# A change to a kernel

A Trainium2 kernel in raw Bass. Each change is traced through the code before it is run; then its result is given, and at the end why.

## The inputs

From the reference program:

~~~python
D_MODEL = 1024
BATCH = 1
SEQ = 512
DEPTH = 1
MIX_WIDTH = D_MODEL
S5_WIDTH = D_MODEL // 4
S5_GROUP_DIM = 16
S5_GROUPS = S5_WIDTH // S5_GROUP_DIM
S5_STATE = 64
SSD_INNER = MIX_WIDTH - S5_WIDTH
SSD_HEAD_DIM = 64
SSD_HEADS = SSD_INNER // SSD_HEAD_DIM
SSD_GROUPS = 4
SSD_HPG = SSD_HEADS // SSD_GROUPS
SSD_STATE = 128
SSD_CONV = 4
SSD_CHUNK = 128
SSD_CONV_DIM = SSD_INNER + 2 * SSD_GROUPS * SSD_STATE
IN_COLS = S5_WIDTH + SSD_INNER + SSD_CONV_DIM + SSD_HEADS
MEM_LEN = 256
XA_HEADS = 4
XA_HEAD_DIM = D_MODEL // XA_HEADS
D_FF = 256 * ((8 * D_MODEL // 3 + 255) // 256)
FFN_CONV = 3
NORM_EPS = 1e-6
CHUNK = 64
Q_BLOCK = 128
MIX_WIDTH_2 = D_MODEL
HG_WIDTH = MIX_WIDTH_2 // 2
HG_HEADS = 4
HG_DK = HG_WIDTH // HG_HEADS
FOX_WIDTH = MIX_WIDTH_2 - HG_WIDTH
FOX_HEADS = 8
FOX_DH = FOX_WIDTH // FOX_HEADS
IN_COLS_2 = 4 * HG_WIDTH + 3 * FOX_WIDTH + FOX_HEADS
N_EXPERT_GROUPS = 4
EXPERTS_PER_GROUP = 4
N_EXPERTS = N_EXPERT_GROUPS * EXPERTS_PER_GROUP
def setup_inputs(seed=0):
    out = dict(first_inputs(seed))
    for name, value in second_inputs(seed + 1).items():
        if name != "x":
            out[name + "_2"] = value
    return out
def setup_inputs(seed=0):
    import zlib
    import numpy as np
    out = dict(_drawn_inputs(seed))
    spreads = {}
    factors = {'s5_lambda_re': 8.0,
     's5_b_re': 3.371,
     's5_b_im': 2.96,
     's5_c_re': 4.027,
     's5_c_im': 2.936,
     'ssd_d': 3.092,
     'xa_norm_w': 6.327,
     'mem_norm_w': 5.215,
     'ffn_norm_w': 2.782,
     'ffn_conv_b': 4.276,
     'hg_norm_2': 4.115,
     'fox_norm_2': 3.467,
     'ffn_norm_2': 2.912,
     'b_group_2': 2.969,
     'b_expert_2': 6.669,
     'final_norm_2': 2.729}
    for name, (base, spread) in spreads.items():
        noise = np.random.default_rng([zlib.crc32(name.encode()), seed]).standard_normal(out[name].shape)
        drawn = base * np.exp(spread * noise) if base else spread * noise
        out[name] = __import__('jax').numpy.asarray(drawn.astype(out[name].dtype))
    for name, factor in factors.items():
        out[name] = (out[name] * factor).astype(out[name].dtype)
    return out
~~~

## The kernel

This version passes the check below. Parts that the changes do not touch are left out, as marked.

~~~python
from collections import namedtuple
import numpy as np
import concourse.bass as bass
from concourse import mybir
F32, F32R, I32 = mybir.dt.float32, mybir.dt.float32r, mybir.dt.int32
ALU, ACT, AX = mybir.AluOpType, mybir.ActivationFunctionType, mybir.AxisListType
P = 128
D = 1024
DB = D // P
T = 512
TT = T // P
MEM = 256
EPS = 1e-6
S5_W, SSD_W, STATE, SSD_H, SSD_G, HD = 256, 768, 128, 12, 4, 64
HPG = SSD_H // SSD_G
XBC_B = (SSD_W + 2 * SSD_G * STATE) // P
XA_H = 4
STEPS = 4
LANES = P // STEPS
TILES = S5_W // LANES
CHUNKS = T // STEPS
# ... lines 22 to 32 left out
Signals = namedtuple("Signals", """
    params rows x0 x1 x_again mem wglu router norm_row zeroed row_stored x_load0 x_load1 stored0 stored1 back0 back1 back2 back3 out
    w_load0 w_load1 w_load2 w_hi w_lo gemm o_hi o_lo evac_a evac_v
    consts m_sq m_sum m_rs m_mul m_hi m_lo n_sq n_add n_sum n_rs n_mul n_hi n_lo n_fin
    s5_act s5_dve s5_pow s5_turn s5_bt s5_tab s5_bu s5_steps s5_rot s5_c s5_skip s5_gelu s5_glu s5_sig s5_gate
    tap0 conv silu dt_turn dt_out
# ... lines 39 to 51 left out
        self.engine, self.sem, self.n = engine, sem, 0
# ... lines 53 to 58 left out
COLS = {}
def _cols():
    at = 0
    for name, n in (("mix_norm", DB), ("xa_norm", DB), ("mem_norm", DB), ("ffn_norm", DB), ("final_norm", DB),
                    ("attn_norm2", DB), ("ffn_norm2", DB), ("ssd_cw", XBC_B * 4), ("ssd_cb", XBC_B), ("ssd_norm", 6),
                    ("ssd_d", 6), ("s5_d", 2), ("ffn_cw", FB * 3), ("ffn_cb", FB), ("hg_l0", 4), ("hg_l1", 4),
                    ("hg_norm", 1), ("fox_norm", 1), ("s5_lr", 8), ("s5_li", 8), ("s5_ldt", 8),
                    ("s5_br", 128), ("s5_bi", 128), ("s5_cr", 128), ("s5_ci", 128)):
        COLS[name] = (at, at + n)
        at += n
    return at
# ... lines 70 to 76 stand in the diff
          ("hq", 2, "vv"), ("hf", 2, "vv"), ("f", 1, "v"), ("hv", 2, "aaaa"), ("fqa", 1, "vv"), ("fka", 1, "vv"),
          ("hg", 2, "vv"), ("fva", 1, "aaaa"), ("fqb", 1, "vv"), ("fkb", 1, "vv"), ("fvb", 1, "aaaa"), ("w_out2", 4, "vv")]
SLOT0, BLOCK0, FINAL_BLOCK, EMPTIED = {}, {}, [], []
for _name, _slots, _by in STREAM:
    SLOT0[_name], BLOCK0[_name] = len(FINAL_BLOCK), len(EMPTIED)
    for _ in range(_slots):
# ... lines 83 to 86 left out
NORMS = ("mix", "ssd", "xa", "ffn", "final")
NORM = {n: i for i, n in enumerate(NORMS)}
NORM_BLOCKS = {"mix": DB, "ssd": 6, "xa": DB, "ffn": DB, "mem": DB}
def counted(**n):
# ... lines 91 to 94 left out
    return dict(out, mem=0)
N_SQ = counted(mix=DB, ssd=6, xa=DB, ffn=DB)
N_ADD = counted(ssd=5, xa=7, ffn=7)
N_MUL = counted(mix=DB, ssd=6)
N_HI = counted(mix=DB, ssd=6, xa=DB, ffn=DB)
OUT = {"s5": 0, "at": 2, "ff": 2 + DB, "sp": 2 + DB + FB}
NormSignals = namedtuple("NormSignals", "sq sum rs mul hi lo")
SLOT_SIZE = {"dt": DB * P, "f": DB * FX_H, "up0": 2 * DB * P, "up1": 2 * DB * P, "dn0": HB * P, "dn1": HB * P}
SIZES = [SLOT_SIZE.get(name, SLOT) for name, slots, by in STREAM for _ in range(slots)]
SLOT_AT = [P * NCOLS + P * sum(SIZES[:g]) for g in range(SLOTS)]
EXPERTS_AT = P * NCOLS + P * sum(SIZES)
def columns(w, c0, cols, step=256):
    v = w.reshape(DB, P, -1).transpose(1, 0, 2)
# ... lines 108 to 114 stand in the diff
    up = a["ffn_w_up"][0].reshape(DB, P, 2, FF).transpose(1, 2, 0, 3)
    dn = a["ffn_w_down"][0].reshape(FB, P, D).transpose(1, 0, 2)
    for half in range(2):
        s += [up[:, :, :, b * P:b * P + P] for b in range(half * HB, half * HB + HB)]
        s += [dn[:, half * HB:half * HB + HB, o * P:o * P + P] for o in range(DB)]
    w = a["w_in_2"][0]
    s += columns(w, 0, 1024) + columns(w, 3584, FX_H, FX_H) + columns(w, 1024, 512)
    for at, n in ((2048, 256), (2560, 256), (1536, 512), (3072, 256), (2304, 256), (2816, 256), (3328, 256)):
        s += columns(w, at, n)
    return s + columns(a["w_out_2"][0], 0, D)
def expert_arrays(a):
    for e in range(E):
        for n in ("w_gate_2", "w_up_2"):
            w = a[n][0, e].reshape(DB, P, EH).transpose(1, 0, 2)
            yield w[:, 0:4]
            yield w[:, 4:8]
        w = a["w_down_2"][0, e].reshape(EH // P, P, D).transpose(1, 0, 2)
        yield w[:, :, 0:512]
        yield w[:, :, 512:D]
# ... lines 134 to 146 left out
class Core:
    def __init__(self, nc, ins, out, dram):
# ... lines 149 to 151 left out
        self.token_norm = NormSignals(s.n_sq, s.n_sum, s.n_rs, s.n_mul, s.n_hi, s.n_lo)
        self.memory_norm = NormSignals(s.m_sq, s.m_sum, s.m_rs, s.m_mul, s.m_hi, s.m_lo)
        self.w_load = (s.w_load0, s.w_load1, s.w_load2)
        self.bank = [nc.alloc_psum_tensor(f"bank{i}", [P, 512], F32) for i in range(8)]
# ... lines 156 to 164 left out
        self.hi, self.lo = m("h_hi", [P, DB, T], F32R), m("h_lo", [P, DB, T], F32R)
# ... lines 166 to 175 left out
        self.dtr = m("dtr", [P, TT, SSD_H])
        m.line()
        xbc_at = m.at
        self.xbc, self.sz = m("xbc", [P, XBC_B, T]), m("sz", [P, 6, T])
        kv_at = m.at
        self.kt, self.vtm = m("kt", [P, DB, MEM]), m("vtm", [P, 2, D])
        free = m.at
        self.sm = m("sm", [P, 6, TT, SSD_H])
        inner = m.at
        self.wglu, self.tmp, self.u = m("wglu", [P, 2, 256]), m("s5t", [P, 2, T]), m("u", [P, 2, T])
        self.sc, self.bt, self.cb = m("s5sc", [P, 15, 8]), m("bt", [P, 2, TILES, P]), m("cb", [P, 2, STEPS + 1, TILES, LANES])
        self.pw, self.mag = m("pw", [P, 9, 2, 8]), m("mag", [P, STEPS, 8])
        self.lam, self.fl = m("lam", [P, 2, STEPS + 1, 8]), m("fl", [P, 2, STEPS, 8])
# ... lines 189 to 195 stand in the diff
        self.bd = Memory(nc, x_at)("bd", [P, 2, TILES, STEPS, LANES])
        m = Memory(nc, inner)
        self.lm, self.ce = m("lm", [P, 2, TT, P]), m("ce", [P, 2, TT, P])
        self.S, self.xdt, self.btm = m("S", [P, TT - 1, SSD_W]), m("xdt", [P, TT, SSD_W]), m("btm", [P, TT, T])
        self.ident_r, self.later = m("ident_r", [P, P], F32R), m("later", [P, P], F32R)
        self.cbt = self.xbc[:, 6:10, :].rearrange("p g (t l) -> p g t l", t=TT)
# ... lines 202 to 204 left out
        self.row_of, self.head_of = x("row_of", [P, SSD_H], F32R), x("head_of", [P, SSD_H])
# ... lines 206 to 209 left out
        self.sq0 = self.xbc[:, 0:DB, :]
        m = Memory(nc, kv_at)
        self.msq, self.mt = m("msq", [P, DB, MEM]), m("mt", [P, DB, MEM])
        m = Memory(nc, h_at)
        m.at += DB * T * 2
        self.mhi = m("m_hi", [P, DB, MEM], F32R)
        m.at += DB * T * 2
        self.mlo = m("m_lo", [P, DB, MEM], F32R)
# ... lines 218 to 222 left out
        self.pa, self.st, self.asc = m("pa", [P, 3, MEM]), m("stt", [P, 2, 3]), m("asc", [P, 3, TT])
# ... lines 224 to 299 left out
    def norm(self, name):
        return self.memory_norm if name == "mem" else self.token_norm
# ... lines 302 to 315 left out
    A, s, size = k.nc.scalar, k.s, SIZES[g]
# ... lines 317 to 321 left out
    V, s, size = k.nc.vector, k.s, SIZES[g]
# ... lines 323 to 325 left out
    A, s, n = k.nc.scalar, k.s, SIZES[g] // 2
# ... lines 327 to 337 left out
    V, s, n = k.nc.vector, k.s, SIZES[g] // 2
# ... lines 339 to 348 left out
def act_split_to(k, g):
    while k.act_slot <= min(g, SLOTS - 1):
        act_split(k, k.act_slot)
        k.act_slot += 1
def dve_split_to(k, g):
    while k.dve_slot <= min(g, SLOTS - 1):
        dve_split(k, k.dve_slot)
        k.dve_slot += 1
def pe_block_start(k, i, g):
    PE, s = k.nc.tensor, k.s
# ... lines 359 to 362 left out
SLOT_BLOCKS = {n: len(by) for n, _, by in STREAM}
def pe_fm(k, stage, slot, j, hi, lo, ready=None, width=T, at=None, cols=256, parts=DB, first=0, stop=None, off=0, after=None):
    PE, s = k.nc.tensor, k.s
    g, i = SLOT0[stage] + slot, BLOCK0[stage] + slot * SLOT_BLOCKS[stage] + j
    at = j * P if at is None else at
    stop = parts if stop is None else stop
    if first == 0:
        pe_block_start(k, i, g)
    ps = k.bank[i % 4][:, 0:width]
    for c in range(first, stop):
        if ready is not None and c >= off:
            PE.wait_ge(k.norm(ready).lo, N_HI[ready] + c - off + 1)
        if after is not None:
            PE.wait_ge(s.o_lo, OUT[after] + c + 1)
        wh, wl = k.w(g, c * cols + at, P)
        PE.matmul(ps, wh, hi[:, c, 0:width], start=c == 0, stop=False)
        PE.matmul(ps, wh, lo[:, c, 0:width], start=False, stop=False)
        m = PE.matmul(ps, wl, hi[:, c, 0:width], start=False, stop=c == parts - 1)
    if stop == parts:
        m.then_inc(s.gemm, 1)
def pe_tm(k, stage, slot, t, blocks, hi, lo, ready=None, first=0, stop=DB):
    PE, s = k.nc.tensor, k.s
    g, i = SLOT0[stage] + slot, BLOCK0[stage] + slot * blocks + t
# ... lines 386 to 388 left out
    for c in range(first, stop):
        if ready is not None:
            PE.wait_ge(k.norm(ready).lo, N_HI[ready] + c + 1)
        wh, wl = k.w(g, c * 256, 256)
        xh, xl = hi[:, c, t * P:t * P + P], lo[:, c, t * P:t * P + P]
        PE.matmul(ps, xh, wh, start=c == 0, stop=False)
        PE.matmul(ps, xl, wh, start=False, stop=False)
# ... lines 396 to 398 left out
def act_empty(k, i, out, func=ACT.Copy, **kw):
    A, s = k.nc.scalar, k.s
    A.wait_ge(s.gemm, i + 1)
    return A.activation(out, k.bank[i % 4][:, 0:out.shape[-1]], func, **kw).then_inc(s.evac_a, 1)
# ... lines 403 to 405 left out
    V, s = k.nc.vector, k.s
# ... lines 407 to 411 left out
    PE, s = k.nc.tensor, k.s
    PE.wait_ge(s.n_add, N_ADD[name] + NORM_BLOCKS[name] - 1)
    PE.matmul(k.bank[bank][:, 0:width], k.ones[:, :], sq[:, 0, 0:width], start=True, stop=True).then_inc(k.norm(name).sum, 1)
def pe_norm_sum_all(k, name, sq, width, bank):
    PE = k.nc.tensor
    n = NORM_BLOCKS[name]
    for b in range(n):
        PE.wait_ge(k.norm(name).sq, N_SQ[name] + b + 1)
        m = PE.matmul(k.bank[bank][:, 0:width], k.ones[:, :], sq[:, b, 0:width], start=b == 0, stop=b == n - 1)
    m.then_inc(k.norm(name).sum, 1)
def act_norm_root(k, name, rs, ps, count):
    A = k.nc.scalar
    A.wait_ge(k.norm(name).sum, NORM.get(name, 0) + 1)
    k.a(A.activation(rs, ps, ACT.Ln, bias=k.eps[:, 0:1], scale=1.0 / count))
    k.a.own()
    A.activation(rs, rs, ACT.Exp, scale=-0.5).then_inc(k.norm(name).rs, 1)
def act_norm_hi(k, name, sq, hi, off, b, width):
    A, s = k.nc.scalar, k.norm(name)
    A.wait_ge(s.mul, N_MUL[name] + b + 1)
    A.activation(hi[:, off + b, 0:width], sq[:, b, 0:width], ACT.Copy).then_inc(s.hi, 1)
def dve_norm_lo(k, name, sq, hi, lo, off, b, width):
    V, s = k.nc.vector, k.norm(name)
    V.wait_ge(s.hi, N_HI[name] + b + 1)
    V.tensor_tensor(lo[:, off + b, 0:width], sq[:, b, 0:width], hi[:, off + b, 0:width].bitcast(F32), ALU.subtract).then_inc(s.lo, 1)
def dve_norm_split(k, name, src, gain, sq, rs, hi, lo, off, blocks, width, slot=None):
    V, s = k.nc.vector, k.norm(name)
# ... lines 438 to 445 left out
def act_residual(k, stage, blk, norm, gain):
    A, s = k.nc.scalar, k.s
    A.wait_ge(s.evac_v, EMPTIED[BLOCK0[stage] + blk][1])
# ... lines 449 to 451 left out
    V, s = k.nc.vector, k.s
# ... lines 453 to 455 left out
    V, s = k.nc.vector, k.s
# ... lines 457 to 480 left out
def pe_turn(k, out, in_):
    n = in_.shape[0]
    return k.nc.tensor.transpose(out, in_, k.ident[0:n, 0:n])
def act_log1p_exp_neg(k, x, e1, u, d, sem_in, n_in, sem_out, n_out):
    A = k.nc.scalar
# ... lines 486 to 489 left out
    A, a = k.nc.scalar, k.a
# ... lines 491 to 493 left out
    A.activation(e1, e1, ACT.Exp, scale=-1.0).then_inc(sem_out, 1)
# ... lines 495 to 498 left out
    V, v = k.nc.vector, k.v
# ... lines 500 to 506 left out
    V, v = k.nc.vector, k.v
# ... lines 508 to 516 left out
    A, s = k.nc.scalar, k.s
# ... lines 518 to 525 left out
    A, s = k.nc.scalar, k.s
# ... lines 527 to 529 left out
    A.activation(r, th, ACT.Sin, scale=0.5).then_inc(s.s5_act, 1)
def dve_s5_angle(k):
    V, v, s = k.nc.vector, k.v, k.s
# ... lines 533 to 553 left out
    V, v, s = k.nc.vector, k.v, k.s
# ... lines 555 to 571 left out
    V, v, s = k.nc.vector, k.v, k.s
# ... lines 573 to 624 left out
    for part, (x, y, op) in enumerate(((br, bi, ALU.subtract), (bi, br, ALU.add))):
# ... lines 626 to 636 left out
def dve_s5_outputs(k):
    V, v, s = k.nc.vector, k.v, k.s
    cr, ci = (k.col(n, 0, 128).rearrange("p (t c) -> p t c", t=8) for n in ("s5_cr", "s5_ci"))
    of_lane = lambda x: x.rearrange("p e (t o) -> p e t o", o=1).broadcast_to([P, STEPS, 8, 16])
    of_power = lambda x: x.rearrange("p (o t) c -> p o t c", o=1).broadcast_to([P, STEPS, 8, 16])
    w1, w2 = (k.tmp[:, i, :].rearrange("p (e t c) -> p e t c", t=8, e=STEPS) for i in range(2))
    re, im = (k.lam[:, i, 1:STEPS + 1, :] for i in range(2))
    V.wait_ge(s.s5_dve, 3)
    for part, (x, y) in enumerate(((cr, ci), (ci, cr))):
        v.own()
        v(V.tensor_tensor(w1, of_lane(re), of_power(x), ALU.mult))
        v(V.tensor_tensor(w2, of_lane(im), of_power(y), ALU.mult))
        v.own()
        for g2 in range(2):
            r0, c0 = 64 * g2, 16 * g2
            rows, sign = slice(r0, r0 + 64), (1.0, -1.0)[part]
            flat_ = lambda w: w[rows, :, :, :].rearrange("p e t c -> p (e t) c")
            v(V.tensor_scalar(k.cb[rows, part, 0, :, c0:c0 + 16], x[rows, :, :], sign, None, ALU.mult))
            out = k.cb[rows, part, 1:STEPS + 1, :, c0:c0 + 16].rearrange("p e t c -> p (e t) c")
            m = V.scalar_tensor_tensor(out, flat_(w1), sign, flat_(w2), ALU.mult, ALU.subtract)
            if part == 1 and g2 == 1:
                m.then_inc(s.s5_dve, 1)
            else:
                v(m)
def act_s5_bt(k):
    A, s = k.nc.scalar, k.s
    for n in range(4):
        A.wait_ge(s.s5_turn, n + 1)
        out = k.bt[:, n // 2, 4 * (n % 2):4 * (n % 2) + 4, :].rearrange("p t c -> p (t c)")
        A.activation(out, k.bank[4 + n][:, :], ACT.Copy).then_inc(s.s5_bt, 1)
def act_s5_steps(k, lanes):
    A, s = k.nc.scalar, k.s
    A.wait_ge(s.evac_a, EMPTIED[BLOCK0["u"] + 1][1])
# ... lines 670 to 675 left out
def act_s5_lags(k):
    A, s = k.nc.scalar, k.s
    A.wait_ge(s.s5_tab, 1)
    for h in range(2):
        A.wait_ge(s.s5_turn, 5 + h)
        lags = k.bank[5 + h][0:LANES, :].rearrange("p (t c) -> p t c", c=P)
        for e in range(STEPS):
            n = LANES * (e + 1)
            A.activation(k.lags[LANES * e:LANES * e + LANES, 4 * h:4 * h + 4, P - n:P], lags[:, :, 0:n], ACT.Copy).then_inc(s.s5_bt, 1)
def pe_s5_matrices(k):
    PE, s = k.nc.tensor, k.s
    PE.wait_ge(s.s5_dve, 3)
    for n in range(4):
        for t in range(4):
            m = pe_turn(k, k.bank[4 + n][:, t * P:t * P + P], k.bd[:, n // 2, 4 * (n % 2) + t, :, :].rearrange("p e c -> p (e c)"))
        m.then_inc(s.s5_turn, 1)
def pe_s5_lags(k):
    PE, s = k.nc.tensor, k.s
    PE.wait_ge(s.s5_dve, 4)
    for h in range(2):
        for t in range(4):
            n = 4 * h + t
            for part in range(2):
                m = PE.matmul(k.bank[5 + h][0:LANES, t * P:t * P + P].rearrange("p (e c) -> p e c", e=STEPS), k.bd[:, part, n, 0, :],
                              k.cb[:, part, 0:STEPS, n, :], start=part == 0, stop=part == 1)
        m.then_inc(s.s5_turn, 1)
def s5_double(k, engine, step, p):
# ... lines 703 to 705 left out
    lc, ls, hc, hs = k.ec[:, :, 0:n], k.es[:, :, 0:n], k.ec[:, :, n:2 * n], k.es[:, :, n:2 * n]
# ... lines 707 to 713 left out
def pool_s5_tables(k):
    G, g, s = k.nc.gpsimd, k.g, k.s
    g(G.memset(k.ec[:, :, 0:1], 1.0))
    g(G.memset(k.es[:, :, 0:1], 0.0))
# ... lines 718 to 732 left out
def pe_s5_in(k, h):
    PE, s = k.nc.tensor, k.s
    PE.wait_ge(s.s5_steps, 4 * STEPS)
    if h:
        PE.wait_ge(s.s5_rot, 4)
    else:
        PE.wait_ge(s.dt_out, 1)
        PE.wait_ge(s.s5_bt, 4 + 2 * STEPS)
    for part in range(2):
        for t in range(4):
            n = 4 * h + t
            m = PE.matmul(k.bank[4 + part][:, t * P:t * P + P], k.bt[:, part, n, :], k.steps[:, n, :], start=True, stop=True)
        m.then_inc(s.s5_bu, 1)
def s5_products(k):
    t = k.tmp[:, :, :].rearrange("p i (t c) -> p i t c", c=CHUNKS)
    return k.gg[:, 0, :, :], k.gg[:, 1, :, :], t[:, 0, :, :], t[:, 1, :, :]
def pe_s5_out(k, h):
    PE, s = k.nc.tensor, k.s
    y = k.bank[6 + h][:, :].rearrange("p (c i) -> p c i", i=STEPS)
    if h:
        PE.wait_ge(s.m_rs, 1)
    for i in range(STEPS):
        for t in range(4):
            r0, n = LANES * t, 4 * h + t
            PE.matmul(y[r0:r0 + LANES, :, i], k.lags[:, n, LANES * i:LANES * i + LANES], k.steps[:, n, :], start=i == 0, stop=False,
                      tile_position=(0, r0), skip_group_check=True)
    for x, product in enumerate(s5_products(k)):
        PE.wait_ge(s.s5_rot, 4 * h + x + 1)
        for i in range(STEPS):
            for t in range(4):
                r0, n = LANES * t, 4 * h + t
                m = PE.matmul(y[r0:r0 + LANES, 1:CHUNKS, i], k.cb[:, x // 2, 1 + i, n, :], product[:, t, 0:CHUNKS - 1], start=False, stop=x == 3,
                              tile_position=(0, r0), skip_group_check=True)
    m.then_inc(s.s5_c, 1)
def dve_s5_step(k, h):
    V, v, s = k.nc.vector, k.v, k.s
    ec, es = (x[:, 4 * h:4 * h + 4, :] for x in (k.ec, k.es))
    re, im = (k.bank[4 + part][:, :].rearrange("p (t c) -> p t c", c=CHUNKS) for part in range(2))
    bu = k.bu[:, 0, :, :], k.bu[:, 1, :, :]
    g0, g1, t0, t1 = s5_products(k)
    V.wait_ge(s.s5_bu, 2 * h + 2)
    V.wait_ge(s.s5_tab, 2)
    v.own()
    if h:
        V.wait_ge(s.s5_c, h)
    v(V.tensor_tensor(g0, re, ec, ALU.mult))
# ... lines 779 to 795 stand in the diff
    V.tensor_tensor(t0, bu[1], ec, ALU.mult).then_inc(s.s5_rot, 1)
    V.tensor_tensor(t1, bu[0], es, ALU.mult).then_inc(s.s5_rot, 1)
def dve_s5_skip(k, h):
    V, s = k.nc.vector, k.s
# ... lines 800 to 802 left out
    A, s = k.nc.scalar, k.s
    A.wait_ge(s.s5_skip, h + 1)
    A.activation(k.u[:, h, :], k.u[:, h, :], ACT.Gelu_apprx_tanh).then_inc(s.s5_gelu, 1)
def act_s5_glu(k):
    A, s = k.nc.scalar, k.s
# ... lines 808 to 810 left out
    for j in range(2):
        A.wait_ge(s.s5_gate, j + 1)
        A.activation(k.hi[:, j, :], k.tmp[:, j, :], ACT.Copy).then_inc(s.o_hi, 1)
def pe_s5_glu(k, h):
    PE, s = k.nc.tensor, k.s
# ... lines 816 to 823 left out
    V, s = k.nc.vector, k.s
# ... lines 825 to 827 left out
def dve_s5_lo(k):
    V, s = k.nc.vector, k.s
    for j in range(2):
        V.wait_ge(s.o_hi, OUT["s5"] + j + 1)
        V.tensor_tensor(k.lo[:, j, :], k.tmp[:, j, :], k.hi[:, j, :].bitcast(F32), ALU.subtract).then_inc(s.o_lo, 1)
def dve_taps(k, pad, taps, w, out, sem):
    V, v = k.nc.vector, k.v
# ... lines 835 to 843 left out
def in_slot(part, n):
    if part == "x":
        return ("xa", n) if n < 3 else (("xb", "xc", "xd", "xe")[n - 3], 0)
    return ("za", "zb", "zc")[n], 0
def pe_keep_on(k, bank, n):
    for _ in range(n):
        pe_turn(k, k.bank[bank][:, 0:P], k.ident[:, :])
def pe_w_in(k):
    PE, s = k.nc.tensor, k.s
    pe_keep_on(k, 6, 30)
    pe_norm_sum_all(k, "mix", k.sq0, T, 7)
    PE.wait_ge(s.n_hi, 1)
    pe_keep_on(k, 6, 12)
# ... lines 857 to 879 stand in the diff
    pe_s5_glu(k, 0)
    for b in range(2, EARLY_KEYS):
        pe_key(k, b)
    pe_s5_glu(k, 1)
def pe_dt(k):
# ... lines 885 to 891 stand in the diff
    act_s5_rate(k)
    for b in range(DB):
        if b in (0, 4):
            A.wait_ge(s.x1 if b else s.x0, 16)
        act_square(k, "mix", k.xt, k.sq0, b, T)
    act_split_to(k, 0)
    A.wait_ge(s.consts, 1)
    act_norm_root(k, "mix", k.rs[:, :], k.bank[7][:, :], D)
    for b in range(DB):
# ... lines 901 to 908 stand in the diff
    for q, turn in enumerate(IN_TURNS):
        for x, (part, n) in enumerate(turn):
            stage, slot = in_slot(part, n)
            act_split_to(k, SLOT0[stage] + slot + 1)
            for j in range(2):
                i = BLOCK0[stage] + 2 * slot + j
                if part == "x":
                    blk = 2 * n + j
                    if blk == 0:
# ... lines 918 to 923 stand in the diff
                                 scale=k.col("ssd_cw", 4 * blk)).then_inc(s.tap0, 1)
                    if blk > 0:
                        silu(blk - 1)
# ... lines 927 to 934 stand in the diff
            if x and q == 0:
                act_s5_steps(k, (2 * x - 2, 2 * x - 1))
            if q == 4:
                A.wait_ge(s.gemm, BLOCK0["wk"])
                for b in range(DB):
                    act_norm_hi(k, "mem", k.msq, k.mhi, 0, b, MEM)
            if x == 0 and q == 0:
# ... lines 942 to 953 stand in the diff
    dve_s5_angle(k)
    V.memset(k.pad[:, :, 0:3], 0.0).then_inc(s.pads_zero, 1)
# ... lines 956 to 968 stand in the diff
                    V.wait_ge(s.tap0, blk + 1)
                    dve_taps(k, k.pad[:, blk % 2, :], 4, k.col("ssd_cw", 4 * blk, 4), k.xbc[:, blk, :], s.conv)
# ... lines 971 to 988 stand in the diff
    both = ssd_both(k)
    return dt, both[:, :, 0:SSD_H], acs, e1, u, both[:, :, SSD_H:2 * SSD_H]
TURNED = 2 * SSD_H * TT
def ssd_both(k):
    return k.sm[:, 1:3, :, :].rearrange("p i t h -> p (i t h)").rearrange("p (t x) -> p t x", t=TT)
def act_ssd_steps(k):
    A, s = k.nc.scalar, k.s
    dt, da, acs, e1, u, d = ssd_small(k)
    act_log1p_exp_neg(k, dt, e1, u, d, s.sd_dve, 1, s.sd_act, 0)
    A.activation(e1, k.rows("a_log", TT, SSD_H), ACT.Exp).then_inc(s.sd_act, 1)
def dve_ssd_steps(k):
    V, s, v = k.nc.vector, k.s, k.v
    dt, da, acs, e1, u, d = ssd_small(k)
    V.wait_ge(s.rows, 16)
    V.wait_ge(s.dt_out, 1)
    v(V.tensor_tensor(dt, k.dtr[:, :, :], k.rows("dt_bias", TT, SSD_H), ALU.add))
# ... lines 1005 to 1014 left out
def pe_key(k, b):
    pe_fm(k, "wk", b // 2, b % 2, k.mhi, k.mlo, "mem" if b == 0 else None, width=MEM)
def pe_value(k, b):
    pe_tm(k, "wv", b // 2, b % 2, 2, k.mhi, k.mlo)
def act_key(k, b):
    act_split_to(k, SLOT0["wk"] + b // 2 + 1)
    act_empty(k, BLOCK0["wk"] + b, k.kt[:, b, :])
def act_value(k, b):
    act_split_to(k, SLOT0["wv"] + b // 2 + 1)
    act_empty(k, BLOCK0["wv"] + b, k.vtm[:, b % 2, 256 * (b // 2):256 * (b // 2) + 256])
def pool_ssd(k):
# ... lines 1026 to 1030 left out
    n = 2 * SSD_H
# ... lines 1032 to 1040 left out
    for h in range(SSD_H):
# ... lines 1042 to 1045 left out
    PE, s = k.nc.tensor, k.s
# ... lines 1047 to 1053 left out
def pe_ssd(k):
    PE, s = k.nc.tensor, k.s
# ... lines 1056 to 1058 left out
    for t in range(TT):
        PE.matmul(k.bank[7][TURNED:TURNED + 2 * SSD_H, t * P:t * P + P], ssd_both(k)[:, t, :], k.ident[:, :], start=True, stop=True, tile_position=(0, TURNED))
    m = pe_turn(k, k.bank[7][0:TURNED, 0:P], ssd_both(k).rearrange("p t x -> p (t x)"))
    m.then_inc(s.sd_pe, 1)
    PE.wait_ge(s.silu, XBC_B)
    PE.wait_ge(s.sd_dve, 7)
    PE.wait_ge(s.s5_sig, 2)
    for t in range(TT):
        if t:
            PE.wait_ge(s.sd_btm, t)
        for g in range(SSD_G):
            m = pe_turn(k, k.bank[6][:, g * P:g * P + P], k.xbc[:, 6 + g, t * P:t * P + P])
# ... lines 1071 to 1073 left out
        for g in range(SSD_G):
            b, c = k.xbc[:, 6 + g, t * P:t * P + P], k.xbc[:, 10 + g, t * P:t * P + P]
            m = PE.matmul(k.bank[7][:, g * P:g * P + P], b, c, start=True, stop=True)
        m.then_inc(s.sd_cb, 1)
        for q in range(2):
            if t:
                PE.wait_ge(s.sd_xdt, 2 * t + q - 1)
            for i in range(3):
                m = pe_turn(k, k.bank[4 + q][:, i * P:i * P + P], k.xbc[:, 3 * q + i, t * P:t * P + P])
# ... lines 1083 to 1099 left out
    for step in range(SSD_H + 2):
        h = step
        if h < SSD_H:
# ... lines 1103 to 1113 left out
        elif step - KEY_HEADS < DB:
# ... lines 1115 to 1118 left out
    PE, s = k.nc.tensor, k.s
# ... lines 1120 to 1136 left out
def act_ssd(k):
    A, s, a = k.nc.scalar, k.s, k.a
# ... lines 1139 to 1154 left out
    for h in range(SSD_H):
# ... lines 1156 to 1166 left out
        elif h - KEY_HEADS < DB:
            act_value(k, h - KEY_HEADS)
        if h - KEY_HEADS == DB:
            act_split_to(k, SLOT0["w_out"] + 1)
# ... lines 1171 to 1175 left out
    for b in range(6):
        act_norm_hi(k, "ssd", k.xbc, k.hi, 2, b, T)
def ssd_square(k, blk):
    k.nc.scalar.wait_ge(k.s.sd_z, blk + 1)
    act_square(k, "ssd", k.sz, k.xbc, blk, T)
def dve_ssd(k):
    V, s, v = k.nc.vector, k.s, k.v
# ... lines 1183 to 1189 left out
    v(V.tensor_tensor(k.row_of[:, :], k.ident[:, TURNED:TURNED + SSD_H], k.ident[:, TURNED + SSD_H:TURNED + 2 * SSD_H], ALU.add))
    v(V.tensor_reduce(k.head_of[:, :], k.ident[:, 0:TURNED + 2 * SSD_H].rearrange("p (j h) -> p h j", h=SSD_H), AX.X, ALU.add))
# ... lines 1192 to 1202 left out
    V.tensor_copy(k.afm[TURNED:TURNED + 2 * SSD_H, :], k.bank[7][TURNED:TURNED + 2 * SSD_H, :]).then_inc(s.sd_dve, 1)
    dve_s5_lo(k)
    dve_split_to(k, SLOT0["wk"] + 2)
# ... lines 1206 to 1215 left out
    hb = lambda x: x.rearrange("p (h o) -> p h o", o=1).broadcast_to([P, SSD_H, HD])
# ... lines 1217 to 1238 left out
        i, blk = h % 2, h // 2
# ... lines 1240 to 1260 left out
def dve_ssd_gate(k, blk):
    V, s, v = k.nc.vector, k.s, k.v
# ... lines 1263 to 1265 left out
    V.tensor_tensor(k.sz[:, blk, :], k.xbc[:, blk, :], k.sz[:, blk, :], ALU.mult).then_inc(s.sd_z, 1)
# ... lines 1267 to 1272 left out
def pe_attention(k):
    PE, s = k.nc.tensor, k.s
    for step in range(AT_STEPS + 2):
        i = step
        if i < AT_STEPS:
            h, t = i // TT, i % TT
            PE.wait_ge(s.evac_a, EMPTIED[BLOCK0["wq"] + 2 * h + 1][1])
# ... lines 1280 to 1304 left out
def act_attention(k):
    A, s = k.nc.scalar, k.s
    for step in range(AT_STEPS + 2):
# ... lines 1308 to 1316 left out
        if i >= 0:
# ... lines 1318 to 1323 left out
            if t == TT - 1:
                for d in range(2):
                    n = 2 * h + d
                    A.wait_ge(s.at_o, n + 1)
                    A.activation(k.hi[:, n, :], out_bank(k, n), ACT.Copy).then_inc(s.o_hi, 1)
        yield
def dve_attention(k):
    V, s, v = k.nc.vector, k.s, k.v
    for step in range(AT_STEPS + 2):
# ... lines 1333 to 1343 left out
        if i >= 0:
# ... lines 1345 to 1350 left out
            if t == TT - 1:
                for d in range(2):
                    n = 2 * h + d
                    V.wait_ge(s.o_hi, OUT["at"] + n + 1)
                    V.tensor_tensor(k.lo[:, n, :], out_bank(k, n), k.hi[:, n, :].bitcast(F32), ALU.subtract).then_inc(s.o_lo, 1)
        yield
def pe_memory(k):
    PE, s = k.nc.tensor, k.s
# ... lines 1359 to 1367 left out
    for b in range(DB):
        pe_fm(k, "wq", b // 2, b % 2, k.hi2, k.lo2, "xa" if b == 0 else None)
        if b == 1:
            PE.wait_ge(s.n_add, N_ADD["xa"] + 7)
# ... lines 1372 to 1387 left out
    A, s = k.nc.scalar, k.s
# ... lines 1389 to 1403 left out
    for _ in steps:
# ... lines 1405 to 1411 left out
def dve_memory(k):
    V, s, v = k.nc.vector, k.s, k.v
# ... lines 1414 to 1419 left out
    for b in range(DB):
        dve_split_to(k, SLOT0["wq"] + b // 2 + 1)
        if b == 1:
            V.wait_ge(s.n_rs, NORM["xa"] + 1)
# ... lines 1424 to 1431 left out
    for _ in steps:
# ... lines 1433 to 1438 left out
    A, s = k.nc.scalar, k.s
# ... lines 1440 to 1447 left out
    V, s = k.nc.vector, k.s
# ... lines 1449 to 1451 left out
    V, s = k.nc.vector, k.s
# ... lines 1453 to 1458 left out
    PE, s = k.nc.tensor, k.s
# ... lines 1460 to 1467 left out
        pe_fm(k, dn, 0, 0, k.ahi, k.alo, at=0, cols=P, parts=HB, stop=HB - 1)
        PE.wait_ge(s.o_lo, OUT["ff"] + HB * (half + 1))
        pe_fm(k, dn, 0, 0, k.ahi, k.alo, at=0, cols=P, parts=HB, first=HB - 1)
        for o in range(1, DB):
            pe_fm(k, dn, o, 0, k.ahi, k.alo, at=0, cols=P, parts=HB)
def act_ffn(k):
    A, s = k.nc.scalar, k.s
    for half in range(2):
        up, dn = f"up{half}", f"dn{half}"
        for j in range(HB):
# ... lines 1478 to 1481 left out
            A.wait_ge(s.evac_v, EMPTIED[BLOCK0[up] + 2 * j + 1][1])
            if n == HB:
                A.wait_ge(s.gemm, BLOCK0["up1"])
# ... lines 1485 to 1490 left out
def dve_ffn(k):
    V, s, v = k.nc.vector, k.s, k.v
# ... lines 1493 to 1495 left out
    V.wait_ge(s.n_rs, NORM["ffn"] + 1)
# ... lines 1497 to 1552 left out
    V, s = k.nc.vector, k.s
# ... lines 1554 to 1557 left out
    V, v, s = k.nc.vector, k.v, k.s
# ... lines 1559 to 1565 left out
    V, s = k.nc.vector, k.s
# ... lines 1567 to 1569 left out
def pool_mix(k):
    G, g, s = k.nc.gpsimd, k.g, k.s
    G.wait_ge(s.n_rs, NORM["final"] + 1)
# ... lines 1573 to 1601 left out
def pe_mix_in(k):
    PE, s = k.nc.tensor, k.s
# ... lines 1604 to 1613 left out
    PE.wait_ge(s.n_rs, NORM["final"] + 1)
# ... lines 1615 to 1627 left out
    for b in range(8):
        pe_values(k, "hv", b)
        if b == 1:
            PE.wait_ge(s.evac_v, EMPTIED[BLOCK0["f"]][1])
# ... lines 1632 to 1645 left out
def act_mix_in(k):
    A, s, a = k.nc.scalar, k.s, k.a
# ... lines 1648 to 1652 left out
    A.activation(k.rs[:, :], k.rs[:, :], ACT.Exp, scale=-0.5).then_inc(s.n_rs, 1)
    A.activation(k.rs1[:, :], k.rs1[:, :], ACT.Exp, scale=-0.5).then_inc(s.n_rs, 1)
    act_split_to(k, SLOT0["hf"])
    for b in range(4):
        A.wait_ge(s.evac_v, EMPTIED[BLOCK0["hq"] + b][1])
# ... lines 1658 to 1661 left out
    for b in range(4):
        A.wait_ge(s.evac_v, EMPTIED[BLOCK0["hf"] + b][1])
# ... lines 1664 to 1684 left out
def dve_mix_in(k):
    V, s, v = k.nc.vector, k.s, k.v
# ... lines 1687 to 1693 left out
    V.wait_ge(s.n_rs, NORM["final"] + 1)
# ... lines 1695 to 1751 left out
def dve_residual_input(k, half):
    V, s, v = k.nc.vector, k.s, k.v
    gain = k.col("final_norm", 0, DB)
    V.wait_ge(s.n_rs, NORM["final"] + 2)
# ... lines 1756 to 1758 left out
    V, s = k.nc.vector, k.s
# ... lines 1760 to 1773 left out
    PE, s = k.nc.tensor, k.s
# ... lines 1775 to 1787 left out
    PE, s = k.nc.tensor, k.s
# ... lines 1789 to 1797 left out
    PE, s = k.nc.tensor, k.s
# ... lines 1799 to 1805 left out
    PE, s = k.nc.tensor, k.s
# ... lines 1807 to 1836 left out
    A, s = k.nc.scalar, k.s
# ... lines 1838 to 1840 left out
    A, s = k.nc.scalar, k.s
# ... lines 1842 to 1845 left out
def act_hgrn(k):
    A, s, a = k.nc.scalar, k.s, k.a
# ... lines 1848 to 1873 left out
    A.wait_ge(s.evac_v, EMPTIED[BLOCK0["hg"] + 3][1])
# ... lines 1875 to 1887 left out
    V, s, v = k.nc.vector, k.s, k.v
# ... lines 1889 to 1898 left out
    V, s = k.nc.vector, k.s
# ... lines 1900 to 1904 left out
    V, s = k.nc.vector, k.s
# ... lines 1906 to 1912 left out
    V, s, v = k.nc.vector, k.s, k.v
# ... lines 1914 to 1927 left out
    V, s, v = k.nc.vector, k.s, k.v
# ... lines 1929 to 1966 left out
    PE, s = k.nc.tensor, k.s
# ... lines 1968 to 1972 left out
def pe_fox_out(k, h):
    PE, s = k.nc.tensor, k.s
    r0, blk = HD * (h % 2), h // 2
# ... lines 1976 to 1978 left out
    if h in (0, 4):
        PE.wait_ge(s.evac_a, EMPTIED[BLOCK0["fvb" if h else "fva"] + 3][1])
# ... lines 1981 to 1984 left out
def pe_fox(k):
    PE, s = k.nc.tensor, k.s
    PE.wait_ge(s.gn_rs, 1)
    PE.wait_ge(s.fx_consts, 1)
    for step in range(FX_STEPS + 2):
        i = step
        if i < FX_STEPS:
# ... lines 1992 to 1995 left out
            if i == 16:
                PE.wait_ge(s.evac_v, EMPTIED[BLOCK0["fkb"]][1])
            elif i == 24:
                PE.wait_ge(s.evac_v, EMPTIED[BLOCK0["fkb"] + 1][1])
# ... lines 2000 to 2004 left out
        if step in KEY_STEPS:
            pe_mix(k, "fkb", step // 4, first=2 * (step % 4), stop=2 * (step % 4) + 2)
        if step in VALUE_STEPS:
            q = VALUE_STEPS.index(step)
            pe_tm(k, "fvb", 0, q // 2, 4, k.hi2, k.lo2, first=4 * (q % 2), stop=4 * (q % 2) + 4)
        if step in OUT_STEPS:
# ... lines 2011 to 2013 left out
        if step in (11, 19, 27):
# ... lines 2015 to 2030 left out
    A, s = k.nc.scalar, k.s
# ... lines 2032 to 2036 left out
def act_mixed_hi(k, n):
    A, s = k.nc.scalar, k.s
# ... lines 2039 to 2042 left out
    A.activation(k.hi[:, n, :], k.hk[:, n, :] if n < 4 else k.fo[:, n - 4, :], ACT.Copy).then_inc(s.o_hi, 1)
def act_fox(k):
    A, s, a = k.nc.scalar, k.s, k.a
    for step in range(FX_STEPS + 2):
# ... lines 2047 to 2070 left out
        elif step in (10, 12, 16, 19):
            b = (10, 12, 16, 19).index(step)
            act_values(k, "fvb", b, k.fv[:, b, 256:512])
        if step in (8, 9):
            act_split_half(k, SLOT0["w_out2"], step - 8)
        elif step in (19, 20):
            act_split_half(k, SLOT0["w_out2"] + 1, step - 19)
        if step in (12, 20, 28):
# ... lines 2079 to 2094 left out
def dve_mixed_lo(k, n):
    V, s = k.nc.vector, k.s
    V.wait_ge(s.o_hi, OUT["sp"] + n + 1)
    V.tensor_tensor(k.lo[:, n, :], k.hk[:, n, :] if n < 4 else k.fo[:, n - 4, :], k.hi[:, n, :].bitcast(F32), ALU.subtract).then_inc(s.o_lo, 1)
def dve_fox_scale(k, j):
    V, s = k.nc.vector, k.s
# ... lines 2101 to 2103 left out
    V, s, v = k.nc.vector, k.s, k.v
    for step in range(FX_STEPS + 2):
# ... lines 2106 to 2129 left out
        if step in (0, 1):
            for b in (2 * step, 2 * step + 1):
                V.scalar_tensor_tensor(k.hk[:, b, :], k.hk[:, b, :], k.col("hg_norm"), k.w1[:, b * T:b * T + T], ALU.mult, ALU.mult).then_inc(s.gn_out, 1)
        elif step in (2, 3):
# ... lines 2134 to 2137 left out
        elif step in (4, 5):
# ... lines 2139 to 2141 left out
        elif step in (6, 7, 8):
# ... lines 2143 to 2146 left out
        elif step in (10, 11):
            dve_split_half(k, SLOT0["w_out2"], step - 10)
        elif step in (21, 22):
# ... lines 2150 to 2158 left out
def pool_zero(k):
# ... lines 2160 to 2165 left out
    for n in range(E, SLOT_TILES):
        G.wait_ge(s.gemm, BLOCK0["up0"] + 2 * (n - E))
# ... lines 2168 to 2172 left out
def pe_w_out2_turn(k, b):
    PE, s = k.nc.tensor, k.s
    PE.wait_ge(s.evac_v, EMPTIED[BLOCK0["w_out2"] + b][1])
# ... lines 2176 to 2188 left out
    PE, s = k.nc.tensor, k.s
# ... lines 2190 to 2207 left out
    A, s, a = k.nc.scalar, k.s, k.a
# ... lines 2209 to 2221 left out
    A, s = k.nc.scalar, k.s
# ... lines 2223 to 2234 left out
    V, s = k.nc.vector, k.s
# ... lines 2236 to 2238 left out
def dve_w_out2(k):
    V, s, v = k.nc.vector, k.s, k.v
# ... lines 2241 to 2243 left out
    for b in range(DB):
        if b >= 2:
            dve_split_to(k, SLOT0["w_out2"] + b // 2 + 1)
        V.wait_ge(s.gemm, BLOCK0["w_out2"] + b + 1)
        V.tensor_tensor(k.xt[:, b, :], k.xt[:, b, :], k.bank[(BLOCK0["w_out2"] + b) % 4][:, :], ALU.add).then_inc(s.evac_v, 1)
# ... lines 2249 to 2289 left out
    PE, s = k.nc.tensor, k.s
# ... lines 2291 to 2303 left out
    A, s = k.nc.scalar, k.s
# ... lines 2305 to 2319 left out
    V, v = k.nc.vector, k.v
# ... lines 2321 to 2332 left out
    V, s = k.nc.vector, k.s
# ... lines 2334 to 2338 left out
    V, s, v = k.nc.vector, k.s, k.v
# ... lines 2340 to 2353 left out
    ohg, oh1, oh2, both, le, ex = (k.r4[:, i, :, :] for i in range(6))
# ... lines 2355 to 2400 left out
    V, s, v = k.nc.vector, k.s, k.v
# ... lines 2402 to 2442 left out
    V, s, v = k.nc.vector, k.s, k.v
# ... lines 2444 to 2457 left out
    V, s, v = k.nc.vector, k.s, k.v
# ... lines 2459 to 2617 left out
    PE = k.nc.tensor
    raws, w_hi, w_lo = moe_parts(k)
    bank = (GATE, GATE, UP, UP) + DOWN
# ... lines 2621 to 2630 left out
    PE, s = k.nc.tensor, k.s
# ... lines 2632 to 2680 left out
        before = lambda *e: q * len(DVE_LOOP) + DVE_BEFORE[e]
# ... lines 2682 to 2698 left out
    A, s = k.nc.scalar, k.s
# ... lines 2700 to 2707 left out
    A, s = k.nc.scalar, k.s
# ... lines 2709 to 2784 left out
    V, s = k.nc.vector, k.s
# ... lines 2786 to 2789 left out
    V, s = k.nc.vector, k.s
# ... lines 2791 to 2794 left out
    V, s = k.nc.vector, k.s
# ... lines 2796 to 2857 left out
    A, s, a = k.nc.scalar, k.s, k.a
# ... lines 2859 to 2867 left out
    V, s, v = k.nc.vector, k.s, k.v
# ... lines 2869 to 2890 left out
def sp_program(k):
# ... lines 2892 to 2897 left out
    SP.dma_start(k.mt[:, :, :], ins["mem_t"].rearrange("(k p) c -> p k c", p=P)).then_inc(s.mem, 16)
# ... lines 2899 to 2916 left out
    A, s, ins = k.nc.scalar, k.s, k.ins
# ... lines 2918 to 2962 left out
def pack_params(a):
    col = lambda v: v.reshape(-1, P).T
    out = np.zeros((P, NCOLS), np.float32)
    def put(name, v):
        lo, hi = COLS[name]
# ... lines 2968 to 3009 left out
~~~

## The check

Each version is built for the chip and then run in the instruction-level simulator with its race detector on. The run must end, and the outputs must be finite and agree with the reference within bounds. A version can fail by a data race, a semaphore race, a deadlock, NaN or inf, wrong values, a read of memory that it has not written, or a refusal by the build. The simulator fills memory that was never written with NaN and refuses most reads of bytes that still belong to an earlier tile. The race detector takes semaphore waits and drains, with what follows from them, as order. Queue order serves between TensorE's matmuls and transposes, except in the row-tile case below; on another engine it does not order a compute instruction's write after an earlier compute instruction's read, whatever the distance. It also counts as data races, when nothing orders them, two engines on one PSUM bank and 32-partition quadrant, reads included; two matmuls from different row tiles of one tiling mode into one bank and quadrant; and two Pool instructions in which different Q7 cores both read or both write the same 16 partitions, the cores being counted from each operand's start partition. A wait on an engine's compute instruction covers its earlier compute instructions. Most reads of SBUF or PSUM bytes last written under another tensor's name are refused, padding included.

## Change 1, to the kernel above

~~~diff
--- before.py
+++ after.py
@@ -70,7 +70,7 @@
 NCOLS = _cols()
 ROWS = {"dt_bias": (0, 12), "a_log": (12, 24), "fox_fb": (24, 32), "router_b": (32, 52)}
 NROWS = 52
-STREAM = [("u", 1, "aa"), ("xa", 3, "aa"), ("dt", 1, "a"), ("xb", 1, "aa"), ("za", 1, "aa"), ("xc", 1, "aa"), ("zb", 1, "aa"),
+STREAM = [("u", 1, "aa"), ("dt", 1, "a"), ("xa", 3, "aa"), ("xb", 1, "aa"), ("za", 1, "aa"), ("xc", 1, "aa"), ("zb", 1, "aa"),
           ("xd", 1, "aa"), ("zc", 1, "aa"), ("xe", 1, "aa"),
           ("wk", 4, "aa"), ("wv", 4, "aa"), ("w_out", 4, "vv"), ("wq", 4, "aa"), ("wo", 4, "vv"),
           ("up0", HB, "vv"), ("dn0", DB, "v"), ("up1", HB, "vv"), ("dn1", DB, "v"),
@@ -108,7 +108,7 @@
     return [v[:, :, c:c + step] for c in range(c0, c0 + cols, step)]
 def slot_arrays(a):
     xbc, z = columns(a["w_in"][0], 1024, 1792), columns(a["w_in"][0], 256, 768)
-    s = columns(a["w_in"][0], 0, 256) + xbc[:3] + columns(a["w_in"][0], 2828 - P, P, P)
+    s = columns(a["w_in"][0], 0, 256) + columns(a["w_in"][0], 2828 - P, P, P) + xbc[:3]
     s += [xbc[3], z[0], xbc[4], z[1], xbc[5], z[2], xbc[6]]
     for n in ("xa_wk", "xa_wv", "w_out", "xa_wq", "xa_wo"):
         s += columns(a[n][0], 0, D)
@@ -189,7 +189,7 @@
         self.pad = m("pad", [P, 2, T + 3])
         self.tt = self.sz[:, 0:4, :].rearrange("p a t -> p (a t)").rearrange("p (i j l) -> p i j l", i=2, j=8)
         self.rm = self.rs[:, 0:MEM]
-        self.ec, self.es = m("ec", [P, TILES, CHUNKS]), self.sz[:, 4:6, :].rearrange("p a (t c) -> p (a t) c", c=CHUNKS)
+        self.ec, self.es = m("ec", [P, TILES, CHUNKS]), self.xbc[:, 12:14, :].rearrange("p a (t c) -> p (a t) c", c=CHUNKS)
         x = Memory(nc, x_at, h_at)
         self.bu, self.gg = x("bu", [P, 2, TILES // 2, CHUNKS]), x("gg", [P, 2, TILES // 2, CHUNKS])
         self.steps, self.lags = x("steps", [P, TILES, CHUNKS]), x("lags", [P, TILES, P])
@@ -779,17 +779,14 @@
     v(V.tensor_tensor(t0, im, es, ALU.mult))
     v(V.tensor_tensor(g1, im, ec, ALU.mult))
     v(V.tensor_tensor(t1, re, es, ALU.mult))
-    yield
     v.own()
     v(V.tensor_tensor(g0, g0, t0, ALU.add))
     v(V.tensor_tensor(g1, g1, t1, ALU.subtract))
-    yield
     v.own()
     for t in range(4):
         mag = k.mag[:, STEPS - 1, 4 * h + t:4 * h + t + 1].broadcast_to([P, CHUNKS])
         for part, g in enumerate((g0, g1)):
             v(V.tensor_tensor_scan(bu[part][:, t, :], mag, g[:, t, :], 0.0, ALU.mult, ALU.add))
-    yield
     v.own()
     V.tensor_tensor(g0, bu[0], ec, ALU.mult).then_inc(s.s5_rot, 1)
     V.scalar_tensor_tensor(g1, bu[1], -1.0, es, ALU.mult, ALU.mult).then_inc(s.s5_rot, 1)
@@ -857,23 +854,28 @@
     for c in range(DB):
         for j in range(2):
             pe_fm(k, "u", 0, j, k.hi, k.lo, "mix", first=c, stop=c + 1)
+    pe_fm(k, "dt", 0, 0, k.hi, k.lo, cols=P)
     for q, turn in enumerate(IN_TURNS):
         for x, (part, n) in enumerate(turn):
             stage, slot = in_slot(part, n)
             for j in range(2):
                 pe_fm(k, stage, slot, j, k.hi, k.lo)
-            if x == 0 and q in (2, 3):
-                pe_s5_out(k, q - 2)
-            if x == 0 and q in (1, 2):
-                pe_s5_in(k, q - 1)
-        if q == 0:
-            PE.wait_ge(s.n_rs, 1)
-            pe_s5_matrices(k)
-            pe_fm(k, "dt", 0, 0, k.hi, k.lo, cols=P)
-            PE.wait_ge(s.s5_bt, 4)
-            pe_norm_sum_all(k, "mem", k.msq, MEM, 7)
-            pe_dt(k)
-            pe_s5_lags(k)
+            if (part, n) == ("x", 0):
+                PE.wait_ge(s.n_rs, 1)
+                pe_dt(k)
+            elif (part, n) == ("x", 3):
+                pe_s5_matrices(k)
+            elif (part, n) == ("z", 0):
+                PE.wait_ge(s.s5_bt, 4)
+                pe_s5_lags(k)
+                pe_norm_sum_all(k, "mem", k.msq, MEM, 7)
+            elif (part, n) == ("x", 4):
+                pe_s5_in(k, 0)
+            elif (part, n) == ("x", 5):
+                pe_s5_in(k, 1)
+                pe_s5_out(k, 0)
+            elif (part, n) == ("x", 6):
+                pe_s5_out(k, 1)
     for b in range(2):
         pe_key(k, b)
     pe_ssd_sums(k)
@@ -885,7 +887,7 @@
     PE, s = k.nc.tensor, k.s
     PE.wait_ge(s.evac_a, EMPTIED[BLOCK0["dt"]][1])
     for t in range(TT):
-        m = pe_turn(k, k.bank[4][:, t * P:t * P + P], k.xbc[:, XBC_B - 1, t * P:t * P + P])
+        m = pe_turn(k, k.bank[4][:, t * P:t * P + P], k.xbc[:, 11, t * P:t * P + P])
     m.then_inc(s.dt_turn, 1)
 def act_w_in(k):
     A, s = k.nc.scalar, k.s
@@ -901,8 +903,10 @@
         act_norm_hi(k, "mix", k.sq0, k.hi, 0, b, T)
     act_split_to(k, 1)
     act_s5_angle(k)
+    act_split_to(k, SLOT0["xa"])
     for j in range(2):
         act_empty(k, BLOCK0["u"] + j, k.u[:, j, :])
+    act_empty(k, BLOCK0["dt"], k.xbc[:, 11, :])
     def silu(blk):
         A.wait_ge(s.conv, blk + 1)
         A.activation(k.xbc[:, blk, :], k.xbc[:, blk, :], ACT.Silu).then_inc(s.silu, 1)
@@ -918,6 +922,8 @@
                         A.wait_ge(s.pads_zero, 1)
                     if blk >= 2:
                         A.wait_ge(s.conv, blk - 1)
+                    if blk == 12:
+                        A.wait_ge(s.s5_rot, 8)
                     act_empty(k, i, k.pad[:, blk % 2, 3:T + 3])
                     A.wait_ge(s.evac_a, EMPTIED[i][1])
                     A.activation(k.xbc[:, blk, :], k.pad[:, blk % 2, 0:T], ACT.Identity, bias=k.col("ssd_cb", blk),
@@ -927,8 +933,6 @@
                 else:
                     if n == 0 and j == 0:
                         A.wait_ge(s.s5_tab, 2)
-                    elif n == 2 and j == 0:
-                        A.wait_ge(s.s5_rot, 8)
                     act_empty(k, i, k.sz[:, 2 * n + j, :], ACT.Silu)
             if part == "x" and n == 6:
                 silu(XBC_B - 1)
@@ -942,12 +946,11 @@
                 A.wait_ge(s.mem, 16)
                 for b in range(DB):
                     act_square(k, "mem", k.mt, k.msq, b, MEM)
-        if q == 0:
-            act_s5_bt(k)
-            act_split_to(k, SLOT0["dt"] + 1)
-            act_empty(k, BLOCK0["dt"], k.xbc[:, XBC_B - 1, :])
+            if (part, n) == ("x", 3):
+                act_s5_bt(k)
+        if q == 1:
+            act_s5_lags(k)
             act_norm_root(k, "mem", k.rm, k.bank[7][:, 0:MEM], D)
-            act_s5_lags(k)
             act_ssd_steps(k)
 def dve_w_in(k):
     V, s, v = k.nc.vector, k.s, k.v
@@ -956,13 +959,15 @@
     dve_norm_split(k, "mix", k.xt, k.col("mix_norm", 0, DB), k.sq0, k.rs, k.hi, k.lo, 0, DB, T, slot=0)
     dve_split_to(k, 1)
     dve_s5_powers(k)
+    dve_split_to(k, SLOT0["xa"])
     for q, turn in enumerate(IN_TURNS):
-        step = dve_s5_step(k, q - 1) if q in (1, 2) else iter(())
         for n_, (part, n) in enumerate(turn):
             stage, slot = in_slot(part, n)
             dve_split_to(k, SLOT0[stage] + slot + 1)
-            if q == 0 and n_ == 1:
+            if (part, n) == ("x", 1):
                 dve_s5_matrices(k)
+            elif (part, n) == ("x", 3):
+                dve_s5_outputs(k)
             if part == "x":
                 for j in range(2):
                     blk = 2 * n + j
@@ -971,18 +976,15 @@
             if part == "x" and n == 6:
                 dve_norm_split(k, "mem", k.mt, k.col("mem_norm", 0, DB), k.msq, k.rm, k.mhi, k.mlo, 0, DB, MEM)
                 dve_split_to(k, SLOT0["wk"] + 1)
-            for _ in range(3):
-                next(step, None)
-        for _ in step:
-            pass
-        if q == 0:
-            dve_split_to(k, SLOT0["dt"] + 1)
-            dve_s5_outputs(k)
-            V.wait_ge(s.dt_turn, 1)
-            tm = k.bank[4][:, :].rearrange("p (t c) -> p t c", t=TT)[:, :, P - SSD_H:P]
-            V.tensor_copy(k.dtr[:, :, :], tm).then_inc(s.dt_out, 1)
+            if (part, n) == ("x", 0):
+                V.wait_ge(s.dt_turn, 1)
+                tm = k.bank[4][:, :].rearrange("p (t c) -> p t c", t=TT)[:, :, P - SSD_H:P]
+                V.tensor_copy(k.dtr[:, :, :], tm).then_inc(s.dt_out, 1)
+        if q == 1:
             dve_ssd_steps(k)
-        if q >= 3:
+        elif q in (2, 3):
+            dve_s5_step(k, q - 2)
+        if q in (3, 4):
             dve_s5_skip(k, q - 3)
 def ssd_small(k):
     dt, acs, e1, u = (k.sm[:, i, :, :] for i in (0, 5, 3, 4))
~~~

### Trace

1. The hunks, in order.
- `STREAM` and `slot_arrays`: `dt` moves from after `xa` to before it, in both lists.
- `es`: from `sz[:, 4:6]` to `xbc[:, 12:14]`.
- `dve_s5_step`: three `yield`s go.
- `pe_w_in`: `dt` gemm before the turns; `pe_dt` (bank 4), `pe_s5_matrices` (4 to 7), `pe_s5_lags` (5, 6), memory sum (7), `pe_s5_in` (4, 5) and `pe_s5_out` (6, 7) hang on named slots.
- `pe_dt`: reads `xbc[:, 11]` instead of 13.
- `act_w_in`: earlier split and `dt` evacuation; `s5_rot` wait moved to `blk == 12`; `act_s5_bt` after x3; lags, memory root and `act_ssd_steps` after turn 1.
- `dve_w_in`: earlier split, `dt` copy after x0, outputs at x3, SSD steps after turn 1, S5 steps after turns 2 and 3, skips at 3 and 4.

2. Stream arithmetic. `IN_TURNS` is not printed; the stream and the old conditions fit (x0,x1,x2), (x3,z0), (x4,z1), (x5,z2), (x6), which is assumed below. Slots were u=0, xa=1..3, dt=4; now u=0, dt=1, xa=2..4, xb=5. Blocks: u=0,1, dt=2, xa=3..8, xb=9,10. Rotating banks: dt in bank 2, x0 in 3 and 0. `slot_arrays` gives u, dt, `xbc[:3]`, then `xbc[3]`: the same order. Sizes and offsets derive from `STREAM`. ACT empties u, u, dt, then xa, giving `evac_a` 1,2,3,4..., as `EMPTIED` would count them. The DMA issue lines are left out, so any special treatment of slot 1 cannot be seen.

3. Does the earlier split block? PE needs slot 1 for dt; both `act_split_to(k, 1)` and `dve_split_to(k, 1)` come first. Slot 2 (x0) may have to wait for the u or dt gemms. Those gemms need norm pieces already issued and slots 0 and 1, not the evacuation of u: blocks 0, 1, 2 occupy three of four banks. DVE's `dve_s5_powers` stands before its slot 2 split, while `act_s5_angle` precedes ACT's. No cycle from the printed lines.

4. `dt` data. ACT writes `xbc[:, 11]` with `act_empty(k, BLOCK0["dt"], ...)`; `sq0` covers only rows 0 to 7. PE waits for `EMPTIED[BLOCK0["dt"]][1]` = 3, transposes row 11 to bank 4 and raises `dt_turn`. DVE copies and raises `dt_out`. Could ACT overwrite row 11 at block 11 too soon? It first waits `conv` at 10; conv increments for blocks 2 on follow the DVE copy, which waited on `dt_turn`. Ordered.

5. Bank 4 after that. `pe_s5_matrices` has no wait on `dt_out`; only `PE.wait_ge(s.s5_dve, 3)`. Does that cover DVE's read of bank 4? DVE makes the copy at the end of x0 and calls `dve_s5_matrices` at x1. The increments inside that function are left out, but value 3 gates the readers of `bd`, which it builds, and `dve_s5_outputs` adds the fourth. So the third falls after the copy and a wait on it covers the copy. Bank 7 was read by ACT's mix root, closed by `PE.wait_ge(s.n_rs, 1)` before `pe_dt`.

6. Banks 5, 6, 7 next. ACT reads 4 to 7 in `act_s5_bt` after x3, `s5_bt` 1..4. PE does z0, waits `s5_bt` 4, then writes lags into 5 and 6 and the memory sum into 7. ACT's `act_s5_lags` raises `s5_bt` by 2*4 to 12, then the root reads bank 7 and raises `m_rs`. `pe_s5_in(0)` after x4 waits 4+8=12 before writing 4 and 5; `pe_s5_out(0)` on bank 6 follows that same wait. `pe_s5_out(1)` on bank 7 waits `m_rs` 1. All readers are covered.

7. Turn 1 for a cycle. ACT: x3, bt (needs `s5_turn` 4, which needs `s5_dve` 3 from x1), z0 (needs `s5_tab` 2 from Pool), lags (needs `s5_turn` 5 and 6), root, SSD steps. DVE: x3 outputs raise `s5_dve` 4 before taps 6 and 7, then the z0 split, then `dve_ssd_steps`. PE: x3, matrices, z0, wait `s5_bt` 4, lags, sum. ACT's z0 evacuation needs only PE's z0 gemm, issued before PE's wait. The memory squares were issued in turn 0. The ACT and DVE SSD exchanges meet after both have served PE. It advances.

8. `bd` shares bytes with `bu` and `gg`: 2*8*4*32 = 2048 words against 1024+1024. `pe_s5_lags` now reads `bd` in turn 1. The first `gg` write is in `dve_s5_step(k, 0)` after turn 2, behind `V.wait_ge(s.s5_bu, 2)`, an increment from a PE matmul later than the lags. The Trainium skill's tensor-engine page says matmuls start and complete in program order, so the read is over. No late `bd` read remains.

9. S5 steps. Step 0 waits `s5_bu` 2 and `s5_tab` 2, reads banks 4 and 5, raises `s5_rot` to 4. `pe_s5_in(1)` after x5 waits 4, raises `s5_bu` to 4; `pe_s5_out(0)` then reads `gg` and `tmp` and raises `s5_c` 1. Step 1, after turn 3, waits `s5_bu` 4 and `s5_c` 1 before its first `g0` write. `pe_s5_out(1)` after x6 waits `s5_rot` 5..8. Does a split block DVE before a step? At z1 it prepares x5 and at z2 it prepares x6; PE's waits between need only DVE work of an earlier turn. The three removed yields are all the function had, so the plain calls really execute, with every `v.own()` kept.

10. New `es`. Size 2*512 = 1024 = 8*128 words, contiguous, SBUF, legal for Pool and DVE. First writer is Pool's memset and doubling; `s5_tab` 2 guards the DVE read. The old `dt` row 13 would have collided, but is now row 11. First overwrite is block 12: ACT waits `s5_rot` 8 before it. `s5_rot` 8 comes from step 1, later than its `ec` and `es` reads, and depends on PE work up to x5 only, so x6 on ACT cannot deadlock it. Block 13 follows on the same ACT queue with that wait already observed. `silu(11)` touches row 11 only.

11. Is dropping the wait at z2 safe? `sz[:, 4:6]` no longer holds `es`; `tt` is `sz[:, 0:4]`, still guarded by `s5_tab` 2 at z0. Safe.

12. `tmp` as `w1`, `w2` in outputs at x3 is read by DVE alone and `own` orders step 0 behind it. Skips: q=3 follows step 1 in issue and uses half 0's output; q=4 uses half 1's, produced after x6. Later PE work starts after both outs, as before.

13. Weighing. No fault was found in the printed lines. The riskiest access is `es` in `xbc[:, 12:14]`, closed by `if blk == 12: A.wait_ge(s.s5_rot, 8)`; second is bank 4's reuse by `pe_s5_matrices`, closed by `s5_dve` 3 following the `dt` copy on DVE. Remaining doubt lies in unseen aliases of `xbc` rows and the unseen load code. The forecast is a pass.

Verdict before the run: it passes the check (chance of passing: 85 in 100).

### Result

The version passed the check. It also gave the right result on a Trainium2 chip.

## Why change 1 passed

A near version failed with a data race:

~~~text
PsumBankConflict: PSUM bank conflict (core 0): PE WRITE(bank5) and the earlier Activation READ(bank5) both use PSUM bank 5, partitions 0-31, and nothing orders them: the earlier instruction is Activation instruction #86 and engine PE is only synchronized with Activation instructions through #78.
Prior Instruction I-8548 : ACT Activation wait:S[s5_turn]>=2 out=[dt.float32@bt_77_set+512:[[2048, 128], [1, 512]]] in=[dt.float32@bank5_set:[[512, 128], [1, 512]], 0, 1, 0] func=ActivationFunctionType.Copy  update:S[s5_bt]++1
[cut]
~~~

From that version to this one:

~~~diff
--- before.py
+++ after.py
@@ -867,6 +867,6 @@
                 pe_s5_matrices(k)
             elif (part, n) == ("z", 0):
+                PE.wait_ge(s.s5_bt, 4)
                 pe_s5_lags(k)
-                PE.wait_ge(s.s5_bt, 4)
                 pe_norm_sum_all(k, "mem", k.msq, MEM, 7)
             elif (part, n) == ("x", 4):
~~~

The tightest place is bank 5 in turn 1. `act_s5_bt` reads banks 4 to 7 on ScalarE. Soon after, `pe_s5_lags` writes `k.bank[5 + h]`, banks 5 and 6, and the memory sum writes bank 7. `pe_s5_lags` itself waits only for `s.s5_dve` at 4, a VectorE count that says nothing about ScalarE's reads. `PE.wait_ge(s.s5_bt, 4)` ahead of it covers all four ScalarE copies.

The near version has the same wait one line lower, after `pe_s5_lags`. Its message names the ScalarE read: `wait:S[s5_turn]>=2`, `out` at `bt` +512, `in` bank 5. That is `act_s5_bt` with n = 1. TensorE was synchronized only through Activation #78, and the read is #86. The message does not name the PE instruction beyond its write to bank 5. Likely it is the h = 0 matmul of `pe_s5_lags`, since that call alone lost the wait. Bank 6 was equally exposed to the n = 2 copy (not run).

The deciding rule, from the message and the Trainium skill's PSUM page, is that two engines may not touch one bank and quadrant unordered. The PSUM page says a collision on the chip raises an error and spoils data. The near version on a chip is not run.

The trace in hindsight. Step 6 decided it: it places the wait on `s5_bt` 4 before the lags write banks 5 and 6 and before the sum writes bank 7. Step 13 names `es` and bank 4 as the riskiest and leaves bank 5 out of the ranking. Step 2 assumed `IN_TURNS`; step 5 rested on the left-out body of `dve_s5_matrices` for the third `s5_dve`; steps 10 and 11 on the left-out Pool table code; step 2 also left the load code open. The passing runs in the simulator and on the chip show no trouble from any of these.

To carry over. When PE calls are moved between turns, list for each PSUM bank the last reader on another engine and check that a wait that covers that read stands before the first new write, not merely before a later one.
